# A change to a kernel

A Trainium2 kernel in raw Bass. Each change is traced through the code before it is run; then its result is given, and at the end why.

## The inputs

From the reference program:

~~~python
D_MODEL = 1024
BATCH = 1
SEQ = 256
DEPTH = 2
N_HEADS = 16
HEAD_DIM = D_MODEL // N_HEADS
ROPE_THETA = 10000.0
NORM_EPS = 1e-6
PLE_DIM = 256
N_MIXERS = 2
N_MOBA_LAYERS = (DEPTH + 1) // 2
N_NSA_LAYERS = DEPTH // 2
NEG_INF = -1e30
FORCE_SCORE = 1e30
MOBA_BLOCK = 256
MOBA_TOPK = 3
MOBA_Q_CHUNK = 16
MOBA_IN = 4 * D_MODEL
NSA_KV_GROUPS = 4
NSA_HEADS_PER_GROUP = N_HEADS // NSA_KV_GROUPS
NSA_KV_DIM = NSA_KV_GROUPS * HEAD_DIM
NSA_N_BRANCH = 3
CMP_LEN = 32
CMP_STRIDE = 16
CMP_HIDDEN = 4 * HEAD_DIM
SEL_BLOCK = 64
SEL_TOPN = 16
WINDOW = 512
NSA_Q_CHUNK = 64
NSA_IN = D_MODEL + 2 * NSA_N_BRANCH * NSA_KV_DIM + NSA_N_BRANCH * N_HEADS + D_MODEL
N_MEM = 256
RMS_EPS = 1e-6
MAX_POS_OFFSET = 1024
MASK_VALUE = -1e30
SSM_GROUPS = 32
SSM_GROUP_CH = 16
SSM_WIDTH = SSM_GROUPS * SSM_GROUP_CH
SSM_STATE = 64
MLA_HEADS = 8
MLA_Q_RANK = 512
MLA_KV_RANK = 256
MLA_NOPE = 64
MLA_ROPE = 32
MLA_V = 64
MLA_WIDTH = MLA_HEADS * MLA_V
Q_BLOCK = 128
HG_HEADS = 4
HG_DK = 128
def setup_inputs(seed=0):
    out = dict(first_inputs(seed))
    for name, value in second_inputs(seed + 1).items():
        if name != "x":
            out[name + "_2"] = value
    return out
def setup_inputs(seed=0):
    import zlib
    import numpy as np
    out = dict(_drawn_inputs(seed))
    spreads = {}
    factors = {'norm_gain': 8.0,
     'moba_q_gain': 8.0,
     'moba_k_gain': 8.0,
     'nsa_q_gain': 8.0,
     'nsa_k_gain': 8.0,
     'nsa_cmp_pe': 3.075,
     'ple_gate_gain': 64.0,
     'ssm_lam_re_2': 64.0,
     'ssm_lam_im_2': 32.344,
     'ssm_b_re_2': 44.424,
     'ssm_b_im_2': 44.496,
     'ssm_c_re_2': 45.224,
     'ssm_c_im_2': 45.072,
     'ssm_log_step_2': 33.856,
     'mla_q_norm_2': 8.0,
     'mla_kv_norm_2': 6.324,
     'hg_lb_2': 21.792,
     'hg_g_norm_2': 22.144,
     'norm_cross_2': 8.0,
     'norm_mem_2': 6.224,
     'ssm_d_2': 8.0,
     'ssm_w_glu_2': 8.0,
     'norm_ffn_2': 8.0,
     'ffn_w_gate_up_2': 3.691,
     'ffn_w_down_2': 3.707}
    for name, (base, spread) in spreads.items():
        noise = np.random.default_rng([zlib.crc32(name.encode()), seed]).standard_normal(out[name].shape)
        drawn = base * np.exp(spread * noise) if base else spread * noise
        out[name] = __import__('jax').numpy.asarray(drawn.astype(out[name].dtype))
    for name, factor in factors.items():
        out[name] = (out[name] * factor).astype(out[name].dtype)
    return out
~~~

## The kernel

This version passes the check below. Parts that the changes do not touch are left out, as marked.

~~~python
from contextlib import ExitStack
import numpy as np
import concourse.bass as bass
from concourse import mybir
from concourse.alu_op_type import AluOpType as ALU
F32 = mybir.dt.float32
F32R = mybir.dt.float32r
I32 = mybir.dt.int32
I8 = mybir.dt.int8
ACT = mybir.ActivationFunctionType
AX = mybir.AxisListType
P = 128
D = 1024
T = 256
TT = T // P
KD = D // P
# ... lines 17 to 19 left out
RING = 6
UNIT = 2048
BANKS = 8
# ... lines 23 to 25 left out
H, HD = 16, 64
KV = 4
# ... lines 28 to 38 left out
V1 = dict(norm0=0, norm1=8, ple0=16, ple1=24, pe=32)
V2 = dict(mix=0, cross=8, mem=16, ffn=24, q=32, kv=36, lb0=38, lb1=42, hgn=46, skip=47,
          lam_re=51, lam_im=67, step=96)
class Line:
    def __init__(self, known):
        self.known = known
        self.count, self.base, self.marks = 0, None, {}
        self.layer = known["layer"] if known else 0
    def mark(self, name, in_layer):
        self.marks[name] = (self.count, in_layer)
    def at(self, name, l):
        if not self.known:
            return 1
        value, in_layer = self.known["marks"][name]
        return value + l * self.layer if in_layer else value
# ... lines 54 to 59 left out
class Hand:
    def __init__(self, prog, name, bank_evac):
        self.p, self.line, self.bank_evac = prog, prog.lines[name], bank_evac
        self.l = 0
    def step(self, ins, mark=None):
        self.line.count += 1
        if mark is not None:
            self.line.mark(mark, self.p.in_layer)
    def last(self):
        return self.line.count + self.l * self.line.layer if self.p.in_layer else self.line.count
    def at(self, who, mark):
        return self.p.lines[who].at(mark, self.l)
    def bank(self, key):
        return self.p.groups[key][0]
    def evac_value(self, key):
        bank, value, in_layer = self.p.groups[key]
        return value + self.l * self.p.bank_layer[bank] if in_layer else value
    def evacuations(self, *keys):
        last = {}
        for key in keys:
            bank, value, _ = self.p.groups[key]
            if bank not in last or value > self.p.groups[last[bank]][1]:
                last[bank] = key
        return [(self.bank_evac[bank], self.evac_value(key)) for bank, key in last.items()]
    def evacuated(self, key, ins):
        self.p.evacs[key] = self.p.evacs.get(key, 0) + 1
# ... lines 86 to 113 left out
def weight_plan_layer(A, l):
# ... lines 115 to 143 left out
    for c in range(0, FF, 256):
        out.append(("fg", (8, 256), kview(A["ffn_w_gate_up_2"][l], 0, 8, c, 256)))
        out.append(("fu", (8, 256), kview(A["ffn_w_gate_up_2"][l], 0, 8, FF + c, 256)))
    for c in range(FF // P // 2):
        out.append(("fd", (2, 1024), kview(A["ffn_w_down_2"][l], 2 * c, 2, 0, 1024)))
    while len(out) % RING:
        out.append(None)
    return out
# ... lines 152 to 161 stand in the diff
        n -= RING
    return kind, first, n
def build(nc, A, out, known, looped):
    plan1 = weight_plan_first(A)
    plan2 = [weight_plan_layer(A, l) for l in range(DEPTH)]
    prog = Program(known)
    with ExitStack() as ctx:
        def sb(name, shape, dt=F32):
            return ctx.enter_context(nc.sbuf_tensor(name, shape, dt))
        def sem(name):
            return ctx.enter_context(nc.semaphore(name))
        banks = [ctx.enter_context(nc.psum_tensor(f"bank{i}", [P, 512], F32)) for i in range(BANKS)]
# ... lines 174 to 179 stand in the diff
        act_done = sem("act_done")
        dve_done = sem("dve_done")
        pool_done = sem("pool_done")
        for name in ("pe", "dve", "act", "pool", "sp"):
            prog.lines[name] = Line(known["lines"][name] if known else None)
        ring = sb("ring", [P, RING, UNIT])
        x = sb("x", [P, TT, D])
        xn = sb("xn", [P, TT, D])
        hT = sb("hT", [P, KD, T])
        ident = sb("ident", [P, P])
        causal3 = sb("causal3", [P, 3, P])
# ... lines 191 to 193 left out
        cos_t = sb("cos_t", [P, P])
# ... lines 195 to 200 left out
        rows = sb("rows", [P, P])
        vt = sb("vt", [P, P])
# ... lines 203 to 207 left out
        hs_b = sb("hs_b", [P, 64])
        hs_c = sb("hs_c", [P, 64])
# ... lines 210 to 213 left out
        memn = sb("memn", [P, KD, T])
# ... lines 215 to 237 left out
        qk = take(2, TT, H, HD)
# ... lines 239 to 243 left out
        zs = take(KD, T)
# ... lines 245 to 259 left out
        x2 = vf.rearrange("p t h d -> p (t h d)").rearrange("p (s g t) -> p s g t", s=2, g=KV)
        flat_v = [sc.rearrange("p a b -> p (a b)")[:, 960 * i:960 * (i + 1)].rearrange("p (j n) -> p j n", j=16)
                  for i in range(2)]
        mem_in = zs.rearrange("p k t -> p (k t)").rearrange("p (t d) -> p t d", t=TT)
# ... lines 264 to 336 left out
        def over_arena(name, at, shape):
            with ExitStack() as scope:
                if at:
                    scope.enter_context(nc.sbuf_tensor(f"{name}_starts", [P, at], F32))
                return scope.enter_context(nc.sbuf_tensor(name, shape, F32R))
# ... lines 342 to 367 left out
        def in_layers(e, eng, body, before=lambda: None):
# ... lines 369 to 387 left out
        def _(pe):
# ... lines 389 to 405 left out
            def closed(key, ins):
                e.step(ins.then_inc(pe_done, 1), ("group", key))
            def unit(name):
                plan, n = unit_at["plan"], unit_at["n"]
                unit_at["n"] += 1
                s = n % RING
                got, (nk, ncol), _ = plan[n]
                assert got == name, (got, name, n)
                value = 16 * (unit_at["base"][s] + slot_loads(plan, n))
                pe.wait_ge(unit_ready[s], value + e.l * 16 * unit_at["layer"][s]
                           if prog.in_layer else value)
                return ring[:, s, 0:nk * ncol].rearrange("p (k n) -> p k n", k=nk)
            def unit_used():
                e.line.mark(("unit", unit_at["plan"] is plan1, unit_at["n"] - 1), prog.in_layer)
# ... lines 420 to 423 left out
            def feature_major(key, w, src, nk, m0, nm, evacs=1):
                b = opened(key, evacs)
                for m in range(nm):
                    for k in range(nk):
                        ins = pe.matmul(b[:, m * T:(m + 1) * T], w[:, k, (m0 + m) * P:(m0 + m + 1) * P],
                                        src[:, k, :], start=(k == 0), stop=(k == nk - 1))
                closed(key, ins)
# ... lines 431 to 443 left out
            def norm_pe(n, evacs=2):
                pe.wait_ge(dve_done, e.at("dve", ("xn", n)))
                for j in range(KD // 2):
                    transposes(("nT", n, j), [(256 * i + P * tt, xn[:, tt, (2 * j + i) * P:(2 * j + i + 1) * P])
                                              for i in range(2) for tt in range(TT)], evacs=evacs)
# ... lines 449 to 451 left out
            def units_fm(name, key, src, count):
                for i in range(count):
                    w = unit(name)
                    feature_major((key, i), w, src, 8, 0, 2)
                    unit_used()
# ... lines 457 to 470 left out
            def causal_scores(key, q, k):
                b = opened(key, 1)
                pe.matmul(b[:, 0:P], q[:, 0:P], k[:, 0:P], start=True, stop=True)
                ins = pe.matmul(b[:, P:3 * P], q[:, P:T], k[:, 0:T], start=True, stop=True)
# ... lines 475 to 487 stand in the diff
            for a in range(2):
                pe.wait_ge(dve_done, e.at("dve", ("roped", "m", a)))
                src = qk[:, a, :, :, :].rearrange("p t h d -> p t (h d)")
# ... lines 491 to 524 left out
            def ple_pe(i):
# ... lines 526 to 533 left out
                unit_used()
                norm_pe(("pl", i))
                norm_ready(("pl", i))
                units_tm("gate", ("pg", i), hT, 4)
            pT_in = pT.rearrange("p a b -> p (a b)")[:, 0:2 * T].rearrange("p (k t) -> p k t", k=2)
            ple_pe(0)
            norm_pe("n1")
            norm_ready("n1")
# ... lines 542 to 553 stand in the diff
                ws = [unit("cmp"), unit("cmp")]
                for m in range(2):
                    for j in range(16):
# ... lines 557 to 577 left out
            pe.wait_ge(dve_done, e.at("dve", ("roped", "n", 0)))
# ... lines 579 to 874 left out
        def _(act):
            e = Hand(prog, "act", bank_evac)
            before = [None]
            def norm_act(n, src, ready=()):
                for s_, v_ in e.evacuations(*ready):
                    act.wait_ge(s_, v_)
                if before[0] is not None:
                    act.wait_ge(pe_done, e.at("pe", ("group", ("nT", before[0], KD // 2 - 1))))
                before[0] = n
                for tt in range(TT):
                    ins = act.activation(xn[:, tt, :], src[:, tt, :], ACT.Square, accum_out=st_a[:, 0, tt:tt + 1])
                    e.step(ins.then_inc(act_done, 1), ("sq", n))
                act.wait_ge(dve_done, e.at("dve", ("ms", n)))
                e.step(act.activation(st_c[:, :], st_b[:, :], ACT.Sqrt).then_inc(act_done, 1), ("rt", n))
            def norm_evac_act(n, gain, dst=hT):
                for j in range(0, KD // 2, 2):
                    act.wait_ge(pe_done, e.at("pe", ("group", ("nT", n, j))))
                    b = banks[e.bank(("nT", n, j))]
                    for i in range(2):
                        k, src = 2 * j + i, b[:, T * i:T * (i + 1)]
                        if gain is None:
                            ins = act.activation(dst[:, k, :], src, ACT.Copy)
                        else:
                            ins = act.activation(dst[:, k, :], src, ACT.Copy, scale=vt[:, gain + k:gain + k + 1])
                        e.evacuated(("nT", n, j), ins.then_inc(bank_evac[e.bank(("nT", n, j))], 1))
            def evac(key, dst, cols, func=ACT.Copy, p=P, src=None):
                act.wait_ge(pe_done, e.at("pe", ("group", key)))
                b = banks[e.bank(key)]
                src = b[0:p, 0:cols] if src is None else src(b)
                if len(dst.shape) == 3 and len(src.shape) == 2:
                    src = src.rearrange("p (a b) -> p a b", a=dst.shape[1])
                if len(dst.shape) == 4 and len(src.shape) == 2:
                    src = src.rearrange("p (a b c) -> p a b c", a=dst.shape[1], b=dst.shape[2])
                e.evacuated(key, act.activation(dst, src, func).then_inc(bank_evac[e.bank(key)], 1))
# ... lines 909 to 913 left out
                        copies(i - lag)
            def causal_exps(s, slot, c0):
                for tt, (a, b) in enumerate(((0, P), (P, 3 * P))):
# ... lines 917 to 935 stand in the diff
                evac(("mz", j), zs[:, 2 * j:2 * j + 2, :], 512, ACT.Silu)
            for j in range(4):
                evac(("mT", 0, j), qT[:, 2 * j:2 * j + 2, :], 512)
# ... lines 939 to 945 left out
            def ple_act(i, ready):
# ... lines 947 to 950 left out
                norm_act(("pl", i), x, ready)
                norm_evac_act(("pl", i), V1[f"ple{i}"])
# ... lines 953 to 955 left out
            act.wait_ge(dve_done, e.at("dve", ("x", 0)))
            norm_act("n1", x)
# ... lines 958 to 975 stand in the diff
            evac(("cv", 1), vcf[0:NCMP, :, :], 256, p=NCMP)
            act.wait_ge(dve_done, e.at("dve", ("hms", "kc")))
            e.step(act.activation(hs_c[0:NCMP, 0:4], hs_b[0:NCMP, 0:4], ACT.Sqrt).then_inc(act_done, 1), ("hrt", "kc"))
# ... lines 979 to 1000 left out
            def layer(l):
# ... lines 1002 to 1006 left out
                e.step(act.activation(s5v[:, 0, :], vt[:, V2["step"]:V2["step"] + SB], ACT.Exp).then_inc(act_done, 1), "s_step")
# ... lines 1008 to 1043 left out
                e.step(act.activation(mst[:, 2, :], mst[:, 1, :], ACT.Sqrt).then_inc(act_done, 1), "mla_rt")
# ... lines 1045 to 1075 left out
                def between_levels(n):
                    name, j = BETWEEN_LEVELS[n]
                    if name != "mo2":
                        dst, func = (hv, ACT.Copy) if name == "hi" else (hg, ACT.Silu)
# ... lines 1080 to 1147 left out
        def _(dve):
            e = Hand(prog, "dve", bank_evac)
            tt_, ts_, stt_ = dve.tensor_tensor, dve.tensor_scalar, dve.scalar_tensor_tensor
            def norm_dve(n, src, dst=xn):
                dve.wait_ge(act_done, e.at("act", ("sq", n)))
                e.step(ts_(st_b[:, :], st_a[:, 0, :], 1.0 / D, EPS, ALU.mult, ALU.add).then_inc(dve_done, 1), ("ms", n))
                dve.wait_ge(act_done, e.at("act", ("rt", n)))
                e.step(dve.reciprocal(st_b[:, :], st_c[:, :]).then_inc(dve_done, 1))
                dve.wait_ge(dve_done, e.last())
                for tt in range(TT):
                    e.step(ts_(dst[:, tt, :], src[:, tt, :], st_b[:, tt:tt + 1], None, ALU.mult).then_inc(dve_done, 1), ("xn", n))
            def norm_evac_dve(n, gain, dst=hT):
                for j in range(1, KD // 2, 2):
                    dve.wait_ge(pe_done, e.at("pe", ("group", ("nT", n, j))))
                    b = banks[e.bank(("nT", n, j))]
                    for i in range(2):
                        k, src = 2 * j + i, b[:, T * i:T * (i + 1)]
                        if gain is None:
                            ins = dve.tensor_copy(dst[:, k, :], src)
                        else:
                            ins = ts_(dst[:, k, :], src, vt[:, gain + k:gain + k + 1], None, ALU.mult)
                        e.evacuated(("nT", n, j), ins.then_inc(bank_evac[e.bank(("nT", n, j))], 1))
            def evac(key, dst, cols, p=P, src=None):
                dve.wait_ge(pe_done, e.at("pe", ("group", key)))
                b = banks[e.bank(key)]
                src = b[0:p, 0:cols] if src is None else src(b)
                if len(dst.shape) == 3 and len(src.shape) == 2:
                    src = src.rearrange("p (a b) -> p a b", a=dst.shape[1])
                e.evacuated(key, dve.tensor_copy(dst, src).then_inc(bank_evac[e.bank(key)], 1))
            def reduce_angle(dst, kk, ang, mark):
                e.step(ts_(kk, ang, 1.0 / (2 * np.pi), ROUND, ALU.mult, ALU.add).then_inc(dve_done, 1))
                dve.wait_ge(dve_done, e.last())
                e.step(ts_(kk, kk, -ROUND, None, ALU.add).then_inc(dve_done, 1))
                dve.wait_ge(dve_done, e.last())
                e.step(stt_(dst, kk, -TWO_PI[0], ang, ALU.mult, ALU.add).then_inc(dve_done, 1))
                dve.wait_ge(dve_done, e.last())
                for part in TWO_PI[1:]:
                    e.step(stt_(dst, kk, -part, dst, ALU.mult, ALU.add).then_inc(dve_done, 1))
                    dve.wait_ge(dve_done, e.last())
                e.step(ts_(dst, dst, PI, -PI, ALU.min, ALU.max).then_inc(dve_done, 1), mark)
                dve.wait_ge(dve_done, e.last())
            def head_norm(n, v, p, count, gain_of, tmp_v):
                e.step(tt_(tmp_v, v, v, ALU.mult).then_inc(dve_done, 1))
                dve.wait_ge(dve_done, e.last())
                e.step(dve.tensor_reduce(hs_a[0:p, 0:count], tmp_v, AX.X, ALU.add).then_inc(dve_done, 1))
                dve.wait_ge(dve_done, e.last())
                e.step(ts_(hs_b[0:p, 0:count], hs_a[0:p, 0:count], 1.0 / HD, EPS, ALU.mult, ALU.add).then_inc(dve_done, 1), ("hms", n))
                dve.wait_ge(act_done, e.at("act", ("hrt", n)))
                e.step(dve.reciprocal(hs_a[0:p, 0:count], hs_c[0:p, 0:count]).then_inc(dve_done, 1))
                dve.wait_ge(dve_done, e.last())
                e.step(tt_(v, v, bc(hs_a[0:p, 0:count], 2, [count, HD]), ALU.mult).then_inc(dve_done, 1))
                dve.wait_ge(dve_done, e.last())
                for part, gain in gain_of:
                    e.step(tt_(part, part, bc(gains[0:p, gain, :], 1, [part.shape[1], HD]), ALU.mult).then_inc(dve_done, 1))
                dve.wait_ge(dve_done, e.last())
            def rope(v, c, s, half, t, mark):
                a, b = v.shape[1], v.shape[2]
                x1, x2_ = v[:, :, :, 0:half], v[:, :, :, half:2 * half]
                c, s = bc(c, 2, [a, b, half]), bc(s, 2, [a, b, half])
                e.step(tt_(t[0], x1, c, ALU.mult).then_inc(dve_done, 1))
                e.step(tt_(t[1], x2_, s, ALU.mult).then_inc(dve_done, 1))
                e.step(tt_(t[2], x2_, c, ALU.mult).then_inc(dve_done, 1))
                e.step(tt_(t[3], x1, s, ALU.mult).then_inc(dve_done, 1))
                dve.wait_ge(dve_done, e.last())
                e.step(tt_(x1, t[0], t[1], ALU.subtract).then_inc(dve_done, 1))
                e.step(tt_(x2_, t[2], t[3], ALU.add).then_inc(dve_done, 1), mark)
                dve.wait_ge(dve_done, e.last())
            def temps(p, a, b, half):
                return [tmp[0:p, i, 0:a * b * half].rearrange("p (a b c) -> p a b c", a=a, b=b) for i in range(4)]
# ... lines 1217 to 1224 left out
            def causal_max(bank_key, s, slot, c0, scale):
                dve.wait_ge(pe_done, e.at("pe", ("group", bank_key)))
                b = banks[e.bank(bank_key)]
                e.evacuated(bank_key, stt_(s, b[:, 0:384], scale, causal3[:, :, :].rearrange("p a b -> p (a b)"),
                                      ALU.mult, ALU.add).then_inc(bank_evac[e.bank(bank_key)], 1))
                for s_, v_ in e.evacuations(bank_key):
# ... lines 1231 to 1236 stand in the diff
            dve.wait_ge(dve_done, e.last())
            for tt in range(TT):
                e.step(ts_(angles[:, 32 * tt:32 * tt + 32], freqs[:, 0:32], pos_f[:, tt:tt + 1], None, ALU.mult).then_inc(dve_done, 1))
                e.step(ts_(angles[:, 96 + 16 * tt:112 + 16 * tt], freqs[:, 32:48], pos_f[:, 3 + tt:4 + tt], None, ALU.mult).then_inc(dve_done, 1))
# ... lines 1241 to 1251 stand in the diff
            dve.wait_ge(dve_done, e.last())
            e.step(ts_(chm[:, 0, 0:1], chm[:, 0, 1:2], -1.0, 1.0, ALU.mult, ALU.add).then_inc(dve_done, 1))
# ... lines 1254 to 1268 stand in the diff
            head_norm("m", qkf, P, 64, [(qkf[:, 0:32, :], 0), (qkf[:, 32:64, :], 1)],
                      tmp.rearrange("p a b -> p (a b)").rearrange("p (n d) -> p n d", d=HD))
            for a in range(2):
                rope(qk[:, a], cos_t[:, 0:64].rearrange("p (t c) -> p t c", t=TT),
                     sin_t[:, 0:64].rearrange("p (t c) -> p t c", t=TT), 32, temps(P, TT, H, 32), ("roped", "m", a))
# ... lines 1274 to 1277 left out
            def m_scores(h):
                if h >= 3:
                    dve.wait_ge(pe_done, e.at("pe", ("group", ("mp", h - 3))))
# ... lines 1281 to 1284 left out
            def gated_out(key, h):
                if h % 2:
                    j = h // 2
                    dve.wait_ge(pe_done, e.at("pe", ("group", (key, j))))
                    b = banks[e.bank((key, j))]
                    e.evacuated((key, j), tt_(oT1[:, j, :], b[:, 0:T], zs[:, j, :], ALU.mult).then_inc(bank_evac[e.bank((key, j))], 1))
# ... lines 1291 to 1293 left out
            def add_x(key, j):
                dve.wait_ge(pe_done, e.at("pe", ("group", (key, j))))
                b = banks[e.bank((key, j))]
                xs = x[:, :, 256 * j:256 * (j + 1)]
                e.evacuated((key, j), tt_(xs, xs, b[:, :].rearrange("p (t c) -> p t c", t=TT), ALU.add).then_inc(bank_evac[e.bank((key, j))], 1))
            def ple_dve(i, key):
# ... lines 1300 to 1305 left out
                for j in range(4):
# ... lines 1307 to 1311 left out
                    e.step(tt_(xs, xs, g_tmp[:, j], ALU.add).then_inc(dve_done, 1), ("x", i))
                    dve.wait_ge(dve_done, e.last())
            ple_dve(0, "mw")
            norm_dve("n1", x)
# ... lines 1316 to 1321 stand in the diff
                v = kvr[:, kind]
                head_norm(n, v, P, 8, [(v, gain)], tmp_rows[:, 0:8, :])
                rope(v.rearrange("p (t g) d -> p t g d", t=TT), cos1, sin1, 32, temps(P, TT, KV, 32), ("roped", n))
            for s in range(2):
                for j in range(2):
                    dve.wait_ge(pe_done, e.at("pe", ("group", ("cx", s, j))))
                    b = banks[e.bank(("cx", s, j))]
                    e.evacuated(("cx", s, j), dve.tensor_copy(
                        x2[HD:P, s, 2 * j:2 * j + 2, 0:T - 1],
                        b[HD:P, :].rearrange("p (g t) -> p g t", g=2)[:, :, 1:T]).then_inc(bank_evac[e.bank(("cx", s, j))], 1))
            for s in range(2):
                for s_, v_ in e.evacuations(("cx", s, 0), ("cx", s, 1)):
                    dve.wait_ge(s_, v_)
                for g in range(KV):
                    for a in range(2):
                        src = x2[:, s, g, 16 * a:16 * a + 240].rearrange("p (n j c) -> p j n c", n=NCMP, c=2)[:, :, :, 0]
# ... lines 1338 to 1348 stand in the diff
            head_norm("kc", v, NCMP, KV, [(v, 3)], tmp_rows[0:NCMP, 0:KV, :])
            rope(v.unsqueeze(1), cos_t[0:NCMP, 64:96].unsqueeze(1), sin_t[0:NCMP, 64:96].unsqueeze(1), 32,
                 temps(NCMP, 1, KV, 32), None)
            e.step(dve.tensor_copy(kcd[0:NCMP], bc(v, 2, [KV, 2, HD])).then_inc(dve_done, 1), "ckv")
            def n_scores(h):
                k = h % 3
                if h >= 3:
                    dve.wait_ge(pe_done, e.at("pe", ("group", ("np", h - 3, 2))))
                dve.wait_ge(pe_done, e.at("pe", ("group", ("ns", h, 0))))
                b = banks[e.bank(("ns", h, 0))]
                e.evacuated(("ns", h, 0), stt_(sc[:, k, 768:800], b[:, 0:32], HD ** -0.5,
                                          cmp_neg.rearrange("p a b -> p (a b)"), ALU.mult, ALU.add).then_inc(bank_evac[e.bank(("ns", h, 0))], 1))
# ... lines 1361 to 1379 left out
            def layer(l):
# ... lines 1381 to 1385 left out
                dve.wait_ge(pe_done, e.at("pe", ("group", "vt2")))
                b = banks[e.bank("vt2")]
                e.evacuated("vt2", dve.tensor_copy(vt[:, :], b[:, 0:P]).then_inc(bank_evac[e.bank("vt2")], 1))
# ... lines 1389 to 1407 left out
                e.step(tt_(sv(11), sv(11), sv(12), ALU.add).then_inc(dve_done, 1))
# ... lines 1409 to 1412 left out
                e.step(ts_(sv(8), sv(8), -2.0, 1.0, ALU.mult, ALU.add).then_inc(dve_done, 1), "s_cos")
# ... lines 1414 to 1418 left out
                e.step(ts_(sv(9), sv(9), -1.0, None, ALU.add).then_inc(dve_done, 1))
# ... lines 1420 to 1638 left out
                for u in range(2):
                    for tt in range(TT):
                        xs = x[:, tt, 512 * u:512 * (u + 1)]
                        dve.wait_ge(pe_done, e.at("pe", ("group", ("xw", u, tt))))
                        b = banks[e.bank(("xw", u, tt))]
                        e.evacuated(("xw", u, tt), tt_(xs, xs, b[:, :], ALU.add).then_inc(bank_evac[e.bank(("xw", u, tt))], 1))
# ... lines 1645 to 1647 left out
                for j in range(KD // 2):
                    dve.wait_ge(bank_evac[e.bank(("nT", "n4", j))], e.evac_value(("nT", "n4", j)) - 2)
                    b = banks[e.bank(("nT", "n4", j))]
                    for k in range(2 * j, 2 * j + 2):
                        ins = stt_(h_low[:, k, :], b[:, T * (k % 2):T * (k % 2 + 1)], vt[:, V2["ffn"] + k:V2["ffn"] + k + 1],
                                   h_high[:, k, :].bitcast(F32), ALU.mult, ALU.subtract)
                        e.evacuated(("nT", "n4", j), ins.then_inc(bank_evac[e.bank(("nT", "n4", j))], 1))
                for i in range(n_down):
# ... lines 1656 to 1658 left out
                    dve.wait_ge(pe_done, e.at("pe", ("group", ("fu", i))))
# ... lines 1660 to 1668 left out
                for tt in range(TT):
                    for c in range(2):
                        xs = x[:, tt, 512 * c:512 * (c + 1)]
                        dve.wait_ge(pe_done, e.at("pe", ("group", ("fd", tt, c))))
                        b = banks[e.bank(("fd", tt, c))]
                        e.evacuated(("fd", tt, c), tt_(xs, xs, b[:, :], ALU.add).then_inc(bank_evac[e.bank(("fd", tt, c))], 1))
                for s_, v_ in e.evacuations(*[("fd", tt, c) for tt in range(TT) for c in range(2)]):
                    dve.wait_ge(s_, v_)
            def product(key, u, j, branch):
                m, k = 4 * u + 2 * j, j % 2
                dve.wait_ge(pe_done, e.at("pe", ("group", (key, u, j))))
# ... lines 1680 to 1694 left out
        def _(pool):
            e = Hand(prog, "pool", bank_evac)
            def select(out, pattern, base, cm, fill, op=ALU.is_ge):
                e.step(pool.affine_select(out=out, in_=out, compare_op=op, fill=fill, base=base,
# ... lines 1699 to 1705 stand in the diff
            for n, half in ((0, HD // 2), (32, ROPE // 2)):
                f = np.float32(10000.0) ** (-np.arange(half, dtype=np.float32) / np.float32(half))
                for i in range(half):
                    e.step(pool.memset(freqs[:, n + i:n + i + 1], float(f[i])).then_inc(pool_done, 1))
            e.step(pool.memset(ones[:, :], 1.0).then_inc(pool_done, 1))
            e.step(pool.memset(causal3[:, :, :], 0.0).then_inc(pool_done, 1))
            e.step(pool.memset(cmp_neg, 0.0).then_inc(pool_done, 1))
# ... lines 1713 to 1721 stand in the diff
                select(m, [[P, TT], [-CS, NCP]], -(CL - 1), 1, fill)
                e.step(pool.memset(m[:, :, NCMP:], fill).then_inc(pool_done, 1))
                pool.wait_ge(pool_done, e.last())
            e.step(pool.memset(level_mask[:, :, :], 0).then_inc(pool_done, 1))
            pool.wait_ge(pool_done, e.last())
            for n, L in enumerate([0] + LEVELS[:-1]):
# ... lines 1728 to 1739 left out
            def normalise(s, slot, c0, norm, mark):
                for tt, (a, b) in enumerate(((0, P), (P, 3 * P))):
                    e.step(scaled(s[:, a:b], s[:, a:b], norm[:, slot, c0 + tt:c0 + tt + 1]).then_inc(pool_done, 1), mark)
# ... lines 1743 to 1749 left out
            for a, n in enumerate(("ks", "kw")):
                pool.wait_ge(dve_done, e.at("dve", ("roped", n)))
                pool.wait_ge(pe_done, e.at("pe", ("group", ("cx", a, 1))))
# ... lines 1753 to 1765 left out
            def layer(l):
# ... lines 1767 to 1769 left out
                e.step(pool.tensor_tensor(e_im[:, :, 0:1], causal3[:, 1, 0:SB].unsqueeze(2),
                                         causal3[:, 1, 0:SB].unsqueeze(2), ALU.add).then_inc(pool_done, 1))
# ... lines 1772 to 1775 left out
                while n < T:
# ... lines 1777 to 1788 left out
                    e.step(pool.tensor_tensor(s2, s2, tm, ALU.add).then_inc(pool_done, 1), "tables")
                    pool.wait_ge(pool_done, e.last())
                    n *= 2
                for blk in range(SB):
# ... lines 1793 to 1803 left out
                    e.step(pool.tensor_tensor(x_st[:, k, 1, :], x_tm[:, 2, :], x_tm[:, 3, :], ALU.add).then_inc(pool_done, 1), ("state", blk))
# ... lines 1805 to 1814 left out
                pool.wait_ge(pe_done, e.at("pe", ("group", ("lo", 3))))
                for buf, n in ((hQ, 2 * HH * T), (hKp, 2 * HH * T), (hA, HH * 3 * P)):
                    flat_buf = buf.rearrange("p a b c -> p (a b c)")
                    zeros = causal3[:, 1, 0:1].to_broadcast([P, n])
                    e.step(pool.tensor_tensor(flat_buf, zeros, zeros, ALU.add).then_inc(pool_done, 1), "h_init")
                def add_merged(key):
                    for u in range(2):
                        for j in range(2):
# ... lines 1823 to 1826 left out
                            e.step(pool.tensor_tensor(mv, mv, m_tmp2[:, j % 2, :], ALU.add).then_inc(pool_done, 1), ("mg", key, 2 * u + j))
# ... lines 1828 to 1833 left out
                for k in range(KD):
                    e.step(scaled(memT[:, k, :], memn[:, k, :], vt[:, V2["mem"] + k:V2["mem"] + k + 1]).then_inc(pool_done, 1), "memT")
# ... lines 1836 to 1843 left out
        @block.sync
        def _(sp):
            e = Hand(prog, "sp", bank_evac)
# ... lines 1847 to 1852 stand in the diff
            def row_view(v):
                return v.rearrange("(r c) -> r c", c=P)
            def load_unit(plan, n, before):
                if plan[n] is None:
                    return
                if before is not None:
                    if before[0] == "unit" and not before[1] and is_split(before[2]):
                        sp.wait_ge(dve_done, e.at("dve", ("low", before[2] - ffn_first)))
                    else:
                        sp.wait_ge(pe_done, e.at("pe", before))
                _, (nk, nc_), src = plan[n]
# ... lines 1864 to 1875 stand in the diff
            start(pos_i[:, 3:5], A["positions_2"][0].rearrange("(t p) -> p t", p=P),
                  allow_slow_non_contiguous=True)
            start(w2s, A["nsa_cmp_w2"][0].rearrange("s (k p) d -> p s k d", p=P))
# ... lines 1879 to 1887 stand in the diff
                                (V2["ffn"], 8, "norm_ffn_2"), (V2["q"], 4, "mla_q_norm_2"), (V2["kv"], 2, "mla_kv_norm_2"),
                                (V2["hgn"], 1, "hg_g_norm_2")):
                    param(rows[c:c + n, :], row_view(A[v][l]))
                for i in range(DEPTH):
                    param(rows[V2["lb0"] + 4 * i:V2["lb0"] + 4 * i + 4, :], row_view(A["hg_lb_2"][i]))
                param(rows[V2["skip"]:V2["skip"] + 4, :], A["ssm_d_2"][l].rearrange("(q g) c -> q (g c)", q=4))
                for c, v in ((V2["lam_re"], "ssm_lam_re_2"), (V2["lam_im"], "ssm_lam_im_2")):
                    param(rows[c:c + SB, :], A[v][l].rearrange("(b g) n -> b (g n)", g=2))
                param(lsr[96:112, :], A["ssm_log_step_2"][l].rearrange("(b g) -> b g", g=2))
                for i, v in enumerate(("ssm_b_re_2", "ssm_b_im_2")):
                    param(b_raw[:, i], A[v][l].rearrange("(b g) n c -> (g n) b c", g=2))
# ... lines 1899 to 1906 stand in the diff
            for l in range(DEPTH):
                for n in range(n_layer):
                    if n >= RING:
                        e.l = l
                        load_unit(plan2[l], n, ("unit", False, n - RING))
                    elif l == 0:
                        load_unit(plan2[l], n, used(prev(n), plan1))
# ... lines 1914 to 1916 left out
                    if n == late and l + 1 < DEPTH:
                        e.l = l
                        for s_, v_ in e.evacuations(("fu", FF // 256 - 1)):
                            sp.wait_ge(s_, v_)
                        params(l + 1)
            e.l = DEPTH - 1
            sp.wait_ge(pe_done, e.at("pe", ("group", ("fu", FF // 256 - 1))))
            sp.dma_start(nfin, A["norm_final_2"].rearrange("(a d) -> a d", a=1).to_broadcast([P, D])).then_inc(out_stored, 16)
            sp.wait_ge(dve_done, e.at("dve", "final"))
            sp.dma_start(out.rearrange("a (t p) d -> p (a t) d", p=P), xn[:, :, :]).then_inc(out_stored, 16)
            sp.wait_ge(out_stored, 32)
# ... lines 1928 to 1941 left out
def kernel(**inputs):
# ... lines 1943 to 1946 left out
    for _ in range(2):
        nc = _bacc.Bacc("TRN2", target_bir_lowering=False, num_devices=1)
        A = {}
        for name in _INS:
            a = arrays[f"in_{name}_dram"]
            A[name] = nc.dram_tensor(f"in_{name}_dram", a.shape, mybir.dt.from_np(a.dtype), kind="ExternalInput").ap()
# ... lines 1953 to 1956 left out
~~~

## The check

Each version is built for the chip and then run in the instruction-level simulator with its race detector on. The run must end, and the outputs must be finite and agree with the reference within bounds. A version can fail by a data race, a semaphore race, a deadlock, NaN or inf, wrong values, a read of memory that it has not written, or a refusal by the build. The simulator fills memory that was never written with NaN and refuses most reads of bytes that still belong to an earlier tile.

## Change 1, to the kernel above

~~~diff
--- before.py
+++ after.py
@@ -152,10 +152,13 @@
 def slot_loads(plan, i):
     return sum(1 for j in range(i % RING, i + 1, RING) if plan[j] is not None)
 GU_LOW = 24000
-START_LOADS = 13
+FIRST_LOADS = 4
+START_LOADS = 9
 GATES_EARLY = 7
 BETWEEN_LEVELS = [("hi", 0), ("hi", 1), ("hg", 0), ("hg", 1), ("mo2", 0), ("mo2", 1), ("mo2", 2), ("mo2", 3)]
 PARAM_LOADS = 17
+def last_unit(plan):
+    return max(n for n, u in enumerate(plan) if u is not None)
 def used(mark, plan):
     kind, first, n = mark
     while plan[n] is None:
@@ -174,6 +177,7 @@
         bank_evac = [sem(f"bank_evac{i}") for i in range(BANKS)]
         unit_ready = [sem(f"unit_ready{i}") for i in range(RING)]
         params_ready = sem("params_ready")
+        first_ready = sem("first_ready")
         start_ready = sem("start_ready")
         out_stored = sem("out_stored")
         pe_done = sem("pe_done")
@@ -475,13 +479,14 @@
                 closed(key, ins)
             def causal_moved(key, s):
                 transposes(key, [(P * j, s[:, P * j:P * (j + 1)]) for j in range(3)])
-            pe.wait_ge(start_ready, 16 * START_LOADS)
-            pe.wait_ge(pool_done, e.at("pool", "constants"))
+            pe.wait_ge(first_ready, 16 * FIRST_LOADS)
+            pe.wait_ge(pool_done, e.at("pool", "ident"))
             transposes("vt1", [(0, rows[0:64, :])])
-            norm_pe("mem")
             norm_pe("n0")
             norm_ready("n0")
             units_tm("q", "mq", hT, 4)
+            pe.wait_ge(start_ready, 16 * START_LOADS)
+            norm_pe("mem")
             units_tm("k", "mk", hT, 4)
             units_tm("v", "mv", hT, 4)
             units_fm("z", "mz", hT, 4)
@@ -542,12 +547,17 @@
             units_tm("q", "nq", hT, 4)
             units_tm("kv", "nk", hT, 6)
             units_tm("gl", "ng", hT, 1)
-            units_fm("z", "nz", hT, 4)
+            for i in range(2):
+                feature_major(("nz", i), unit("z"), hT, 8, 0, 2)
+                unit_used()
             for s in range(2):
                 pe.wait_ge(pool_done, e.at("pool", ("dup", s)))
                 for j in range(2):
                     transposes(("cx", s, j), [(T * i + P * tt, dup[:, s, tt * KV + 2 * j + i, :, :].rearrange("p c d -> p (c d)"))
                                               for i in range(2) for tt in range(TT)], evacs=2)
+            for i in range(2, 4):
+                feature_major(("nz", i), unit("z"), hT, 8, 0, 2)
+                unit_used()
             for s in range(2):
                 pe.wait_ge(dve_done, e.at("dve", ("flat", s)))
                 b = opened(("ch", s), 1)
@@ -917,19 +927,22 @@
                     ins = act.activation(s[:, a:b], s[:, a:b], ACT.Exp, bias=a_max[:, slot, c0 + tt:c0 + tt + 1],
                                          accum_out=a_sum[:, slot, c0 + tt:c0 + tt + 1])
                     yield ins
+            act.wait_ge(first_ready, 16 * FIRST_LOADS)
+            norm_act("n0", x)
+            for s_, v_ in e.evacuations("vt1"):
+                act.wait_ge(s_, v_)
+            norm_evac_act("n0", V1["norm0"])
             act.wait_ge(start_ready, 16 * START_LOADS)
             act.wait_ge(dve_done, e.at("dve", "reduced"))
             e.step(act.activation(sin_t[:, :], tr_b[:, :], ACT.Sin).then_inc(act_done, 1))
             e.step(act.activation(cos_t[:, :], tr_b[:, :], ACT.Sin, scale=0.5).then_inc(act_done, 1), "sines")
-            norm_act("mem", mem_in)
-            norm_evac_act("mem", None, memn)
-            norm_act("n0", x)
-            for s_, v_ in e.evacuations("vt1"):
-                act.wait_ge(s_, v_)
-            norm_evac_act("n0", V1["norm0"])
             for a, name in ((0, "mq"), (1, "mk")):
                 for j in range(4):
                     evac((name, j), qk[:, a, :, 4 * j:4 * j + 4, :].rearrange("p t h d -> p t (h d)"), 512)
+                    if name == "mq" and j == 2:
+                        norm_act("mem", mem_in)
+                if name == "mq":
+                    norm_evac_act("mem", None, memn)
             act.wait_ge(dve_done, e.at("dve", ("hms", "m")))
             e.step(act.activation(hs_c[:, :], hs_b[:, :], ACT.Sqrt).then_inc(act_done, 1), ("hrt", "m"))
             for j in range(4):
@@ -958,18 +971,22 @@
             norm_evac_act("n1", V1["norm1"])
             for j in range(4):
                 evac(("nq", j), qk[:, 0, :, 4 * j:4 * j + 4, :].rearrange("p t h d -> p t (h d)"), 512)
+            def head_root(n, c):
+                act.wait_ge(dve_done, e.at("dve", ("hms", n)))
+                e.step(act.activation(hs_c[:, 0:c], hs_b[:, 0:c], ACT.Sqrt).then_inc(act_done, 1), ("hrt", n))
             for j in range(6):
                 evac(("nk", j), kvr[:, j, :, :], 512)
+                if j == 1:
+                    head_root("nq", 32)
             evac(("ng", 0), gl_s[:, :, :, :], 96, ACT.Sigmoid)
-            for j in range(4):
+            for j, n in enumerate(("ks", "kw")):
+                head_root(n, 8)
                 evac(("nz", j), zs[:, 2 * j:2 * j + 2, :], 512, ACT.Silu)
-            for n, c in (("ks", 8), ("kw", 8), ("nq", 32)):
-                act.wait_ge(dve_done, e.at("dve", ("hms", n)))
-                e.step(act.activation(hs_c[:, 0:c], hs_b[:, 0:c], ACT.Sqrt).then_inc(act_done, 1), ("hrt", n))
-                if n == "kw":
-                    for s in range(2):
-                        for j in range(2):
-                            evac(("cx", s, j), x2[0:HD, s, 2 * j:2 * j + 2, :], 512, p=HD)
+            for s in range(2):
+                for j in range(2):
+                    evac(("cx", s, j), x2[0:HD, s, 2 * j:2 * j + 2, :], 512, p=HD)
+            for j in range(2, 4):
+                evac(("nz", j), zs[:, 2 * j:2 * j + 2, :], 512, ACT.Silu)
             for s in range(2):
                 evac(("ch", s), hid[:, s, :, :], 120, ACT.Gelu_apprx_tanh)
             evac(("cv", 0), kcf[0:NCMP, :, :], 256, p=NCMP)
@@ -1231,6 +1248,14 @@
                     dve.wait_ge(s_, v_)
                 dve.tensor_reduce(a_max[:, slot, c0:c0 + 1], s[:, 0:P], AX.X, ALU.max, negate=True)
                 return dve.tensor_reduce(a_max[:, slot, c0 + 1:c0 + 2], s[:, P:3 * P], AX.X, ALU.max, negate=True)
+            dve.wait_ge(first_ready, 16 * FIRST_LOADS)
+            dve.wait_ge(pe_done, e.at("pe", ("group", "vt1")))
+            b = banks[e.bank("vt1")]
+            e.evacuated("vt1", dve.tensor_copy(vt[:, 0:64], b[:, 0:64]).then_inc(bank_evac[e.bank("vt1")], 1))
+            for s_, v_ in e.evacuations("vt1"):
+                dve.wait_ge(s_, v_)
+            norm_dve("n0", x)
+            norm_evac_dve("n0", V1["norm0"])
             dve.wait_ge(start_ready, 16 * START_LOADS)
             dve.wait_ge(pool_done, e.at("pool", "constants"))
             e.step(dve.tensor_copy(pos_f[:, 0:5], pos_i[:, 0:5]).then_inc(dve_done, 1))
@@ -1241,11 +1266,6 @@
             e.step(ts_(angles[:, 64:96], freqs[:, 0:32], pos_f[:, 2:3], None, ALU.mult).then_inc(dve_done, 1))
             dve.wait_ge(dve_done, e.last())
             reduce_angle(tr_b[:, :], tr_a[:, :], angles[:, :], "reduced")
-            dve.wait_ge(act_done, e.at("act", "sines"))
-            e.step(tt_(cos_t[:, :], cos_t[:, :], cos_t[:, :], ALU.mult).then_inc(dve_done, 1))
-            dve.wait_ge(dve_done, e.last())
-            e.step(ts_(cos_t[:, :], cos_t[:, :], -2.0, 1.0, ALU.mult, ALU.add).then_inc(dve_done, 1))
-            dve.wait_ge(dve_done, e.last())
             e.step(ts_(chm_i[:, 1:2], chm_i[:, 0:1], 4, 1, ALU.logical_shift_right, ALU.bitwise_and).then_inc(dve_done, 1))
             dve.wait_ge(dve_done, e.last())
             e.step(dve.tensor_copy(chm[:, 0, 1:2], chm_i[:, 1:2]).then_inc(dve_done, 1))
@@ -1254,15 +1274,13 @@
             dve.wait_ge(dve_done, e.last())
             e.step(ts_(chm[:, 1, :], chm[:, 0, :], -1.0, None, ALU.mult).then_inc(dve_done, 1))
             dve.wait_ge(dve_done, e.last())
-            dve.wait_ge(pe_done, e.at("pe", ("group", "vt1")))
-            b = banks[e.bank("vt1")]
-            e.evacuated("vt1", dve.tensor_copy(vt[:, 0:64], b[:, 0:64]).then_inc(bank_evac[e.bank("vt1")], 1))
-            for s_, v_ in e.evacuations("vt1"):
-                dve.wait_ge(s_, v_)
             norm_dve("mem", mem_in)
             norm_evac_dve("mem", None, memn)
-            norm_dve("n0", x)
-            norm_evac_dve("n0", V1["norm0"])
+            dve.wait_ge(act_done, e.at("act", "sines"))
+            e.step(tt_(cos_t[:, :], cos_t[:, :], cos_t[:, :], ALU.mult).then_inc(dve_done, 1))
+            dve.wait_ge(dve_done, e.last())
+            e.step(ts_(cos_t[:, :], cos_t[:, :], -2.0, 1.0, ALU.mult, ALU.add).then_inc(dve_done, 1))
+            dve.wait_ge(dve_done, e.last())
             for s_, v_ in e.evacuations(*[("mq", j) for j in range(4)], *[("mk", j) for j in range(4)]):
                 dve.wait_ge(s_, v_)
             qkf = qk.rearrange("p a t h d -> p (a t h d)").rearrange("p (n d) -> p n d", d=HD)
@@ -1316,6 +1334,11 @@
             norm_evac_dve("n1", V1["norm1"])
             cos1, sin1 = (t[:, 0:64].rearrange("p (t c) -> p t c", t=TT) for t in (cos_t, sin_t))
             tmp_rows = tmp.rearrange("p a b -> p (a b)").rearrange("p (n d) -> p n d", d=HD)
+            for s_, v_ in e.evacuations(*[("nq", j) for j in range(4)]):
+                dve.wait_ge(s_, v_)
+            v = qkf[:, 0:32, :]
+            head_norm("nq", v, P, 32, [(v, 2)], tmp_rows[:, 0:32, :])
+            rope(qk[:, 0], cos1, sin1, 32, temps(P, TT, H, 32), ("roped", "n", 0))
             for n, kind, gain in (("ks", 2, 4), ("kw", 4, 5)):
                 for s_, v_ in e.evacuations(("nk", kind)):
                     dve.wait_ge(s_, v_)
@@ -1338,11 +1361,6 @@
                         c0 = V1["pe"] + 16 * s + 8 * a
                         e.step(tt_(flat_v[s][:, 8 * a:8 * a + 8, NCMP * g:NCMP * (g + 1)], src,
                                   bc(vt[:, c0:c0 + 8], 2, [8, NCMP]), ALU.add).then_inc(dve_done, 1), ("flat", s))
-            for s_, v_ in e.evacuations(*[("nq", j) for j in range(4)]):
-                dve.wait_ge(s_, v_)
-            v = qkf[:, 0:32, :]
-            head_norm("nq", v, P, 32, [(v, 2)], tmp_rows[:, 0:32, :])
-            rope(qk[:, 0], cos1, sin1, 32, temps(P, TT, H, 32), ("roped", "n", 0))
             for s_, v_ in e.evacuations(("cv", 0)):
                 dve.wait_ge(s_, v_)
             v = kcf[0:NCMP, :, :]
@@ -1699,7 +1717,10 @@
                                              pattern=pattern, channel_multiplier=cm).then_inc(pool_done, 1))
                 pool.wait_ge(pool_done, e.last())
             e.step(pool.memset(rows[:, :], 0.0).then_inc(pool_done, 1), "rows_clear")
+            e.step(pool.memset(ident[:, :], 0.0).then_inc(pool_done, 1))
             pool.wait_ge(pool_done, e.last())
+            select(ident[:, :], [[-1, P]], 0, 1, 1.0, ALU.not_equal)
+            e.line.mark("ident", False)
             e.step(pool.iota(pos_i[:, 0:2], [[P, TT]], base=0, channel_multiplier=1).then_inc(pool_done, 1))
             e.step(pool.iota(pos_i[:, 2:3], [[0, 1]], base=CL - 1, channel_multiplier=CS).then_inc(pool_done, 1))
             e.step(pool.iota(chm_i[:, 0:1], [[0, 1]], base=0, channel_multiplier=1).then_inc(pool_done, 1))
@@ -1713,9 +1734,6 @@
             e.step(pool.memset(cmp_on, 1.0).then_inc(pool_done, 1))
             e.step(pool.memset(kcT, 0.0).then_inc(pool_done, 1))
             e.step(pool.memset(vcf, 0.0).then_inc(pool_done, 1))
-            e.step(pool.memset(ident[:, :], 0.0).then_inc(pool_done, 1))
-            pool.wait_ge(pool_done, e.last())
-            select(ident[:, :], [[-1, P]], 0, 1, 1.0, ALU.not_equal)
             for i in (0, 2):
                 select(causal3[:, i, :], [[-1, P]], 0, 1, NEG)
             for m, fill in ((cmp_neg, NEG), (cmp_on, 0.0)):
@@ -1847,6 +1865,9 @@
             def start(dst, src, **how):
                 sp.dma_start(dst, src, **how).then_inc(start_ready, 16)
                 loads.append(1)
+            def first(dst, src):
+                sp.dma_start(dst, src).then_inc(first_ready, 16)
+                loads.append(1)
             def param(dst, src):
                 sp.dma_start(dst, src).then_inc(params_ready, 16)
                 loads.append(1)
@@ -1864,12 +1885,16 @@
                 s = n % RING
                 sp.dma_start(ring[:, s, 0:nk * nc_].rearrange("p (k n) -> p k n", k=nk), src).then_inc(unit_ready[s], 16)
             loads = []
-            start(x[:, :, :], A["x"][0].rearrange("(t p) d -> p t d", p=P))
+            first(x[:, :, :], A["x"][0].rearrange("(t p) d -> p t d", p=P))
+            sp.wait_ge(pool_done, e.at("pool", "rows_clear"))
+            first(rows[0:16, :], A["norm_gain"].rearrange("l (r c) -> (l r) c", c=P))
+            first(rows[16:32, :], A["ple_gate_gain"].rearrange("l (r c) -> (l r) c", c=P))
+            first(rows[32:64, :], A["nsa_cmp_pe"][0].rearrange("s (j i) d -> (s j) (i d)", i=2))
+            assert len(loads) == FIRST_LOADS
+            loads.clear()
+            for n in range(RING):
+                load_unit(plan1, n, None)
             start(mem_in, A["mem_2"][0].rearrange("(t p) d -> p t d", p=P))
-            sp.wait_ge(pool_done, e.at("pool", "rows_clear"))
-            start(rows[0:16, :], A["norm_gain"].rearrange("l (r c) -> (l r) c", c=P))
-            start(rows[16:32, :], A["ple_gate_gain"].rearrange("l (r c) -> (l r) c", c=P))
-            start(rows[32:64, :], A["nsa_cmp_pe"][0].rearrange("s (j i) d -> (s j) (i d)", i=2))
             for i, (name, n) in enumerate((("moba_q_gain", 1), ("moba_k_gain", 1), ("nsa_q_gain", 1), ("nsa_k_gain", 3))):
                 src = A[name].rearrange("a d -> a d") if n == 1 else A[name].rearrange("a b d -> a (b d)")
                 start(gains[:, i:i + n, :].rearrange("p a b -> p (a b)"), src.to_broadcast([P, n * HD]))
@@ -1879,9 +1904,6 @@
             for i in range(2):
                 start(p_in[:, i], A["p"][i, 0].rearrange("(t p) d -> p t d", p=P))
             assert len(loads) == START_LOADS
-            for n in range(len(plan1)):
-                load_unit(plan1, n, ("unit", True, n - RING) if n >= RING else None)
-            last1 = plan1
             def params(l):
                 loads.clear()
                 for c, n, v in ((V2["mix"], 8, "norm_mix_2"), (V2["cross"], 8, "norm_cross_2"), (V2["mem"], 8, "norm_mem_2"),
@@ -1899,8 +1921,12 @@
                 for i, v in enumerate(("ssm_c_re_2", "ssm_c_im_2")):
                     param(c_raw[:, i], A[v][l].rearrange("(q g) c n -> (g c) q n", q=4))
                 assert len(loads) == PARAM_LOADS
-            sp.wait_ge(dve_done, e.at("dve", ("x", 1)))
-            params(0)
+            early = last_unit(plan1) - 2
+            for n in range(RING, len(plan1)):
+                if n == early:
+                    sp.wait_ge(pe_done, e.at("pe", ("group", ("no", KD - 1))))
+                    params(0)
+                load_unit(plan1, n, ("unit", True, n - RING))
             n_layer = len(plan2[0])
             late = n_layer - 4
             prev = lambda n: ("unit", True, len(plan1) + n - RING)
~~~

### Trace

1. Hunks in order.
- Constants: `FIRST_LOADS = 4`, `START_LOADS = 9`, helper `last_unit`, new semaphore `first_ready`.
- PE start: waits `first_ready` 64 and pool "ident"; `norm_pe("mem")` (reads `xn`) moves behind the mq units.
- PE NSA: "nz" units split 0-1 and 2-3 around the "cx" transposes.
- ACT start: n0 first; `norm_act("mem")` (writes `xn`, `st_a`) after the mq 2 evacuation; `memn` evacuations after mq 3.
- ACT NSA: roots in order nq, ks, kw (`hs_b`, `hs_c`); `zs` and `x2` evacuations reordered.
- DVE: vt1 and n0 first; `cos_t` fix-up after the mem norm; nq norm and rope before ks, kw.
- Pool: `ident` built early, new mark.
- SP: `x` and `rows` on `first_ready`; units 0-5 before the start loads; `params(0)` (`rows`, `lsr`, `b_raw`, `c_raw`) now behind PE group ("no", 7) instead of dve ("x", 1).

2. Counts. `first` runs for `x` and three `rows` pieces: 4 loads, wait 64. Start loads: `mem_in` 1, gains 4, `pos_i` 1, `w2s` 1, `p_in` 2 = 9, wait 144; 4 + 9 = 13, the old constant. Two DMA streams no longer share a count, and each wait is the full total. The Trainium skill, "DMA: Bandwidth & Descriptors", states that only the full count shows all data landed; both waits meet that. `loads.clear()` precedes the second assert.

3. `ident`. Memset, `pool.wait_ge(pool_done, e.last())`, then `select`, which steps the count; the mark "ident" takes that count, 3. PE waits for it before vt1. Does the removed wait leave the `causal3` memset unordered against its selects? The removed block held `pool.wait_ge(pool_done, e.last())` and a `select` that ends with another such wait. After the change the sequence is: memsets of `causal3`, `cmp_neg`, `cmp_on`, `kcT`, `vcf`, then directly `select(causal3[:, 0, :], ...)`. `select` issues `affine_select(out=out, in_=out)` first and waits only afterwards. The last pool wait before it is the one inside the `ident` select, at count 3, long before `pool.memset(causal3[:, :, :], 0.0)`. The lines between are all printed (iotas, freqs, memsets) and hold no wait. So the select reads and rewrites `causal3[:, 0, :]` with no semaphore after the memset that wrote it. The Trainium skill, "GPSIMD Engine Reference", warns that consecutive Pool instructions are no barrier between the cores and that completion gates only what waits on the semaphore. The hazard it measures is a read of partitions another core wrote; here the partitions match, so the values may come out right. The kernel nonetheless guards every memset-then-select pair with a wait (`ident`, `level_mask`), and this pair has lost its own. This is an unordered write and read of SBUF, present on every schedule, at the start of the run. The second select (i = 2) and those on `cmp_neg`, `cmp_on` follow the wait that ends the first select and are ordered.

4. Start-up deadlock? PE: vt1, nT n0 (needs dve xn n0), mq 0-3, nT mem (needs dve xn mem), mk. DVE n0 needs act sq and rt of n0; ACT needs only `first_ready` and dve ms. ACT then waits dve "reduced", which follows DVE's n0 evacuations. ACT evacuates mq 0-2, then `norm_act("mem")`; DVE `norm_dve("mem")` waits for sq. PE's mq 3 needs a free bank: groups vt1, four nT, mq 0-2 take eight banks if allotted in turn, and vt1 is evacuated first. The bank allotment is left out. No cycle shows.

5. `xn` reuse. `norm_act("mem")` overwrites `xn`, which the n0 transposes read; `act.wait_ge(pe_done, ... ("nT", before[0], KD // 2 - 1))` with `before[0] = "n0"` closes it. The next norm, ("pl", 0), then waits on ("nT", "mem", 3). `st_a`: DVE's read for n0 (ms) precedes ACT's rt n0, ahead of the new square. `st_b` is rewritten at ms mem after DVE waited on later `dve_done` values. `mem_in` arrives under `act.wait_ge(start_ready, ...)`.

6. `mem_in` aliases `zs`. ACT's mz evacuations write it; DVE's last read is xn mem. ACT waits dve ("hms", "m") before them, and that count lies above xn mem, so the write is ordered. Does `qk` overlap `mem_in`? Both come from `take` under different names; its body is left out.

7. `cos_t`. DVE waits act "sines", squares, waits, scales, waits; rope "m" follows. `vt[:, 0:64]` is read by both evacuators after the "vt1" evacuation waits. PE no longer waits "constants" at the start, but mk follows xn mem, which follows `dve.wait_ge(pool_done, ... "constants")`, so later PE reads of pool constants are covered through DVE.

8. NSA order. ACT: nq 0-3, nk 0, 1, root nq; DVE gives hms nq after the nq evacuations. Root ks comes after nk 2-5 and ng; DVE reaches hms ks after evacuation ("nk", 2). Root kw likewise with ("nk", 4). `hs_c` rewritten at root ks: the wait on hms ks covers the nq reciprocal. `tmp` is reused after rope's closing wait. PE: nz 0, 1, then waits pool dup, which needs roped ks, kw; these need ACT's roots, and root kw follows evacuation nz 0, whose group PE issued before waiting. cx, then nz 2, 3, evacuated by ACT before ch. The ring use order z0..z3 is unchanged. `x2` aliases `vf`, written at the same relative point. No cycle.

9. `params(0)`. It writes `rows`, last read by the vt1 transpose, covered by the later `pe_done` value. `b_raw`, `c_raw`, `lsr` may lie over arena bytes still used by the output projection or ple 1; their placement is left out, so this stays open. The wait on ("no", 7) sits before unit `early`; PE reaches that group without later units provided at least the last three units follow attention, which the four "gate" units of ple 1 satisfy. Units 0-5 load with no wait into slots never used before.

10. Weighing. The certain fault is step 3: the `causal3` memset and the first `affine_select` on it lost the waits between them. It arises in the pool prologue, and on every schedule. The placement question of step 9 is only possible and comes much later. The forecast is a data race on `causal3[:, 0, :]`; a pass would need the same-engine pair to count as ordered without a semaphore.

Verdict before the run: it fails with a data race (chance of passing: 14 in 100).

### Result

The version failed with a data race.

~~~text
RaceCondition: Single-core race (core 0)
READ(causal3) without proper synchronization with prior op WRITE(causal3) which is Pool instruction #61, but this READ is only synchronized with Pool instructions through #8.
Prior Instruction I-8994 :  PL Memset out=[dt.float32@causal3_set:[[384, 128], [1, 384]]] mode=Const constant=0  update:S[pool_done]++1
Current Instruction I-8999 :  PL TensorScalarAffineSelect out=[dt.float32@causal3_set:[[384, 128], [1, 128]]] in=[R[Pool_val_-246811958_9000], dt.float32@causal3_set:[[384, 128], [1, 128]]] base=0 pattern=[[-1, 128]] channel_multiplier=1 compare_op=AluOpType.is_ge fill_value=nan  update:S[pool_done]++1
~~~

## Trying a fix

Step 3 found this. Prior write #61 (I-8994) is the `causal3` memset; the unsynchronized read is the first `affine_select`, I-8999. Its coverage through #8 likely ends at the moved `ident` select. A repair can restore a wait on `e.last()` between the memsets and the selects.

~~~diff
--- before.py
+++ after.py
@@ -1735,4 +1735,5 @@
             e.step(pool.memset(kcT, 0.0).then_inc(pool_done, 1))
             e.step(pool.memset(vcf, 0.0).then_inc(pool_done, 1))
+            pool.wait_ge(pool_done, e.last())
             for i in (0, 2):
                 select(causal3[:, i, :], [[-1, P]], 0, 1, NEG)
~~~

The wait covers the `causal3`, `cmp_neg` and `cmp_on` memsets before any select touches them, while `ident` stays early. It adds no `pool_done` increment, so no mark or count moves, and Pool waits only on its own earlier work, so it brings no deadlock. The remaining risk is a fault the first one hid, chiefly `params(0)` writing `lsr`, `b_raw` or `c_raw` too soon, since their placement is left out. Chance of passing: 72 in 100.

The patched version passed the check.

The run confirms that one wait after `pool.memset(vcf, 0.0)` cures the reported race in the simulator; the patched version was not run on a chip. The wait restores an order the selects need. It gives up no part of the change: `ident` stays early, and `params(0)` and the mem norm stay moved. Nothing in the run bears out the feared early write of `lsr`, `b_raw` or `c_raw`. The printed lines show no other place to mend.

## Why change 1 failed

The deciding rule, which the message bears out: the race detector asks for a wait or an explicit drain before a Pool read of bytes that an earlier Pool instruction wrote, whatever the queue order. Before the change, the wait between the `ident` memset and its select stood after the other mask memsets and so protected them too.

Harm on a chip is not settled (not run). The Trainium skill, "GPSIMD Engine Reference", measures stale reads where a different core wrote the partitions. Both instructions here start at partition 0 over 128 partitions, so each core likely reads what it wrote itself.

The trace in hindsight. Step 3 decided it. Step 8 stated one dependency that the printed waits speak against: it said the pool mark `dup` needs roped ks and kw. Each printed Pool wait on `("roped", n)` is followed by a wait on PE group `("cx", a, 1)`, which PE issues only after waiting for `("dup", a)`. So each `("dup", a)` must be marked before the wait pair for that `a`, and these printed waits on `roped` cannot be what it needs. The lines that write `dup` and their own waits are left out. This had no bearing on the result.

Step 4 rested on the left-out bank allotment. Steps 6 and 9 rested on left-out placement (`take`, `b_raw`, `c_raw`, `lsr`). Step 9 also assumed the tail of `plan1`, which is not printed.

The patched version differs from the failing one by one line and keeps the early `params(0)` and the moved mem norm. The doubts of steps 4, 6 and 9 therefore close for the simulator's check and remain unsettled for a chip.

To carry over. When a block holding a wait on the engine's own semaphore moves earlier in a raw Bass Pool or Vector stream, list every write issued between its new and its old position, and, against read-after-write races like this one, check that a wait or an explicit drain still stands before the first later read of each in that stream. A helper such as `select`, which waits only after issuing, does not order its own input.
